# Namespace objects, semaphore declarations and the program entry point of the RG-LRU / sliding-window attention kernel

A Trainium2 kernel in raw Bass, reviewed for correctness before it was run.

## The reference

~~~python
import jax, jax.numpy as jnp
from jax import lax
import numpy as np
D_MODEL = 1024
BATCH = 1
SEQ = 2048
DEPTH = 2
DEC_BATCH = 1
DEC_SEQ = 64
PAST_LEN = 2048
CHUNK = 64
N_A_LAYERS = DEPTH // 2
N_B_LAYERS = DEPTH - N_A_LAYERS
D_RNN = D_MODEL
GATE_BLOCK = 256
N_GATE_BLOCKS = D_RNN // GATE_BLOCK
CONV_W = 4
LRU_C = 8.0
HEAD_DIM = 64
N_HEADS = D_MODEL // HEAD_DIM
N_KV = 2
GROUP = N_HEADS // N_KV
WINDOW = 128
WIN_CHUNKS = WINDOW // CHUNK
EPS = 1e-6
NEG = -1e30
kernel_name = "yoco_rglru_swa_sink_stream_step"
def _rmsnorm(x, g):
    xf = x.astype(jnp.float32)
    y = xf * lax.rsqrt(jnp.mean(xf * xf, axis=-1, keepdims=True) + EPS)
    return (y * g.astype(jnp.float32)).astype(x.dtype)
def _causal_conv(u, buf, w, b):
    t = u.shape[1]
    up = jnp.concatenate([buf.astype(u.dtype), u], axis=1)
    out = b
    for j in range(CONV_W):
        out = out + w[j] * up[:, j:j + t]
    return out, up[:, -(CONV_W - 1):]
def _block_diag(u, w, b):
    bsz, t, _ = u.shape
    ub = u.reshape(bsz, t, N_GATE_BLOCKS, GATE_BLOCK)
    return jnp.einsum('btnc,ncd->btnd', ub, w).reshape(bsz, t, D_RNN) + b
def _rglru(u, h0, w_gx, b_gx, w_ga, b_ga, lam):
    uf = u.astype(jnp.float32)
    i_t = jax.nn.sigmoid(_block_diag(u, w_gx, b_gx).astype(jnp.float32))
    r_t = jax.nn.sigmoid(_block_diag(u, w_ga, b_ga).astype(jnp.float32))
    log_a = LRU_C * r_t * jax.nn.log_sigmoid(lam.astype(jnp.float32))
    a = jnp.exp(log_a)
    mult = jnp.sqrt(-jnp.expm1(2.0 * log_a))
    bx = mult * i_t * uf
    bx = bx.at[:, 0].add(a[:, 0] * h0.astype(jnp.float32))
    def combine(l, r):
        return (l[0] * r[0], r[0] * l[1] + r[1])
    _, h = lax.associative_scan(combine, (a, bx), axis=1)
    return h, h[:, -1]
def _layer_a(x, conv_buf, h0, norm_g, w_in, cw, cb, w_gx, b_gx, w_ga, b_ga, lam, w_out):
    u = _rmsnorm(x, norm_g) @ w_in
    xb, gate = jnp.split(u, 2, axis=-1)
    xc, new_buf = _causal_conv(xb, conv_buf, cw, cb)
    h, h_last = _rglru(xc, h0, w_gx, b_gx, w_ga, b_ga, lam)
    y = (h * jax.nn.silu(gate.astype(jnp.float32))).astype(x.dtype) @ w_out
    return x + y, new_buf.astype(conv_buf.dtype), h_last.astype(h0.dtype)
def _shared_kv(x, norm_g, w_kv, k_norm):
    bsz, t, _ = x.shape
    kv = _rmsnorm(x, norm_g) @ w_kv
    k, v = jnp.split(kv, 2, axis=-1)
    k = _rmsnorm(k.reshape(bsz, t, N_KV, HEAD_DIM), k_norm)
    v = v.reshape(bsz, t, N_KV, HEAD_DIM)
    return k, v
def _sink_attention(q, k, v, sink, valid):
    s = jnp.einsum('bnqhgd,bnkhd->bnhgqk', q.astype(jnp.float32), k.astype(jnp.float32))
    s = s * (HEAD_DIM ** -0.5)
    s = jnp.where(valid[None, :, None, None, None, :], s, NEG)
    sk = sink.astype(jnp.float32).reshape(1, 1, N_KV, GROUP, 1, 1)
    m = jnp.maximum(jnp.max(s, axis=-1, keepdims=True), sk)
    p = jnp.exp(s - m)
    denom = jnp.sum(p, axis=-1, keepdims=True) + jnp.exp(sk - m)
    return jnp.einsum('bnhgqk,bnkhd->bnqhgd', p / denom, v.astype(jnp.float32))
def _band_attend(q, k, v, sink):
    bsz, s = q.shape[:2]
    nc = s // CHUNK
    qc = q.reshape(bsz, nc, CHUNK, N_KV, GROUP, HEAD_DIM)
    pad = ((0, 0), (WINDOW, 0), (0, 0), (0, 0))
    kp = jnp.pad(k, pad).reshape(bsz, nc + WIN_CHUNKS, CHUNK, N_KV, HEAD_DIM)
    vp = jnp.pad(v, pad).reshape(bsz, nc + WIN_CHUNKS, CHUNK, N_KV, HEAD_DIM)
    kb = jnp.concatenate([kp[:, j:j + nc] for j in range(WIN_CHUNKS + 1)], axis=2)
    vb = jnp.concatenate([vp[:, j:j + nc] for j in range(WIN_CHUNKS + 1)], axis=2)
    key_pos = (jnp.arange(nc)[:, None] * CHUNK
               + jnp.arange((WIN_CHUNKS + 1) * CHUNK)[None, :] - WINDOW)
    o = _sink_attention(qc, kb, vb, sink, key_pos >= 0)
    return o.reshape(bsz, s, N_HEADS * HEAD_DIM)
def _step_attend(q, k_all, v_all, sink):
    bsz, t = q.shape[:2]
    qc = q.reshape(bsz, 1, t, N_KV, GROUP, HEAD_DIM)
    valid = jnp.ones((1, k_all.shape[1]), dtype=bool)
    o = _sink_attention(qc, k_all[:, None], v_all[:, None], sink, valid)
    return o.reshape(bsz, t, N_HEADS * HEAD_DIM)
def _layer_b(x, k_att, v_att, is_prompt, norm_g, w_in, q_norm, sink, w_out):
    bsz, t, _ = x.shape
    u = _rmsnorm(x, norm_g) @ w_in
    q, gate = jnp.split(u, 2, axis=-1)
    q = _rmsnorm(q.reshape(bsz, t, N_HEADS, HEAD_DIM), q_norm)
    if is_prompt:
        o = _band_attend(q, k_att, v_att, sink)
    else:
        o = _step_attend(q, k_att, v_att, sink)
    y = (o * jax.nn.silu(gate.astype(jnp.float32))).astype(x.dtype) @ w_out
    return x + y
def _trunk(x, conv_state, h_state, k_cache, v_cache, is_prompt, params):
    (norm_a, w_in_a, conv_w, conv_b, w_gate_x, b_gate_x, w_gate_a, b_gate_a, lru_lambda,
     w_out_a, norm_kv, w_kv, k_norm, norm_b, w_in_b, q_norm, sinks, w_out_b) = params
    new_conv, new_h = [], []
    k_att = v_att = k_buf = v_buf = None
    for layer in range(DEPTH):
        if layer < N_A_LAYERS:
            i = layer
            x, cbuf, hl = _layer_a(x, conv_state[i], h_state[i], norm_a[i], w_in_a[i], conv_w[i],
                                   conv_b[i], w_gate_x[i], b_gate_x[i], w_gate_a[i], b_gate_a[i],
                                   lru_lambda[i], w_out_a[i])
            new_conv.append(cbuf)
            new_h.append(hl)
        else:
            if layer == N_A_LAYERS:
                k_new, v_new = _shared_kv(x, norm_kv, w_kv, k_norm)
                if is_prompt:
                    k_att, v_att = k_new, v_new
                else:
                    k_att = jnp.concatenate([k_cache.astype(k_new.dtype), k_new], axis=1)
                    v_att = jnp.concatenate([v_cache.astype(v_new.dtype), v_new], axis=1)
                k_buf, v_buf = k_att[:, -WINDOW:], v_att[:, -WINDOW:]
            j = layer - N_A_LAYERS
            x = _layer_b(x, k_att, v_att, is_prompt, norm_b[j], w_in_b[j], q_norm[j], sinks[j],
                         w_out_b[j])
    return x, jnp.stack(new_conv), jnp.stack(new_h), k_buf, v_buf
def setup_inputs(seed: int = 0) -> dict:
    key = jax.random.key(seed)
    ks = jax.random.split(key, 32)
    f32 = jnp.float32
    nrm = lambda k, shape, scale: jax.random.normal(k, shape, f32) * scale
    u = jax.random.uniform(ks[14], (N_A_LAYERS, D_RNN), f32, 0.9, 0.999)
    return {
        "x_prompt": nrm(ks[0], (BATCH, SEQ, D_MODEL), 1.0),
        "x_sample": nrm(ks[1], (DEC_BATCH, DEC_SEQ, D_MODEL), 1.0),
        "state_conv": nrm(ks[2], (N_A_LAYERS, DEC_BATCH, CONV_W - 1, D_RNN), 1.0),
        "state_rglru": nrm(ks[3], (N_A_LAYERS, DEC_BATCH, D_RNN), 0.5),
        "cache_k_win": nrm(ks[4], (DEC_BATCH, WINDOW, N_KV, HEAD_DIM), 1.0),
        "cache_v_win": nrm(ks[5], (DEC_BATCH, WINDOW, N_KV, HEAD_DIM), 1.0),
        "norm_a": 1.0 + nrm(ks[6], (N_A_LAYERS, D_MODEL), 0.02),
        "w_in_a": nrm(ks[7], (N_A_LAYERS, D_MODEL, 2 * D_RNN), D_MODEL ** -0.5),
        "conv_w": nrm(ks[8], (N_A_LAYERS, CONV_W, D_RNN), CONV_W ** -0.5),
        "conv_b": nrm(ks[9], (N_A_LAYERS, D_RNN), 0.02),
        "w_gate_x": nrm(ks[10], (N_A_LAYERS, N_GATE_BLOCKS, GATE_BLOCK, GATE_BLOCK), GATE_BLOCK ** -0.5),
        "b_gate_x": nrm(ks[11], (N_A_LAYERS, D_RNN), 0.02),
        "w_gate_a": nrm(ks[12], (N_A_LAYERS, N_GATE_BLOCKS, GATE_BLOCK, GATE_BLOCK), GATE_BLOCK ** -0.5),
        "b_gate_a": nrm(ks[13], (N_A_LAYERS, D_RNN), 0.02),
        "lru_lambda": jnp.log(u) - jnp.log1p(-u),
        "w_out_a": nrm(ks[15], (N_A_LAYERS, D_RNN, D_MODEL), D_RNN ** -0.5),
        "norm_kv": 1.0 + nrm(ks[16], (D_MODEL,), 0.02),
        "w_kv": nrm(ks[17], (D_MODEL, 2 * N_KV * HEAD_DIM), D_MODEL ** -0.5),
        "k_norm": 1.0 + nrm(ks[18], (HEAD_DIM,), 0.02),
        "norm_b": 1.0 + nrm(ks[19], (N_B_LAYERS, D_MODEL), 0.02),
        "w_in_b": nrm(ks[20], (N_B_LAYERS, D_MODEL, 2 * N_HEADS * HEAD_DIM), D_MODEL ** -0.5),
        "q_norm": 1.0 + nrm(ks[21], (N_B_LAYERS, HEAD_DIM), 0.02),
        "sinks": nrm(ks[22], (N_B_LAYERS, N_HEADS), 0.5),
        "w_out_b": nrm(ks[23], (N_B_LAYERS, N_HEADS * HEAD_DIM, D_MODEL), (N_HEADS * HEAD_DIM) ** -0.5),
    }
def reference(x_prompt, x_sample, state_conv, state_rglru, cache_k_win, cache_v_win,
              norm_a, w_in_a, conv_w, conv_b, w_gate_x, b_gate_x, w_gate_a, b_gate_a, lru_lambda,
              w_out_a, norm_kv, w_kv, k_norm, norm_b, w_in_b, q_norm, sinks, w_out_b):
    params = (norm_a, w_in_a, conv_w, conv_b, w_gate_x, b_gate_x, w_gate_a, b_gate_a, lru_lambda,
              w_out_a, norm_kv, w_kv, k_norm, norm_b, w_in_b, q_norm, sinks, w_out_b)
    bp = x_prompt.shape[0]
    conv0 = jnp.zeros((N_A_LAYERS, bp, CONV_W - 1, D_RNN), x_prompt.dtype)
    h0 = jnp.zeros((N_A_LAYERS, bp, D_RNN), x_prompt.dtype)
    y_prompt, conv_p, h_p, k_p, v_p = _trunk(x_prompt, conv0, h0, None, None, True, params)
    y_sample, conv_s, h_s, k_s, v_s = _trunk(x_sample, state_conv, state_rglru, cache_k_win,
                                             cache_v_win, False, params)
    return (y_prompt, y_sample, conv_p, h_p, k_p, v_p, conv_s, h_s, k_s, v_s)
_drawn_inputs = setup_inputs
def setup_inputs(seed=0):
    import zlib
    import numpy as np
    out = dict(_drawn_inputs(seed))
    spreads = {}
    factors = {'b_gate_x': 7.186,
     'b_gate_a': 8.0,
     'norm_kv': 2.853,
     'k_norm': 2.835,
     'norm_b': 8.0,
     'q_norm': 8.0,
     'sinks': 8.0}
    for name, (base, spread) in spreads.items():
        noise = np.random.default_rng([zlib.crc32(name.encode()), seed]).standard_normal(out[name].shape)
        drawn = base * np.exp(spread * noise) if base else spread * noise
        out[name] = __import__('jax').numpy.asarray(drawn.astype(out[name].dtype))
    for name, factor in factors.items():
        out[name] = (out[name] * factor).astype(out[name].dtype)
    return out
~~~

## The kernel before

This version passed the check below.

Parts that the change does not touch are left out, as marked.

~~~python
from contextlib import ExitStack
from types import SimpleNamespace
import concourse.bass as bass
from concourse import mybir
from concourse.alu_op_type import AluOpType as ALU
F32 = mybir.dt.float32
F32R = mybir.dt.float32r
ACT = mybir.ActivationFunctionType
AX = mybir.AxisListType
P = 128
D = 1024
NB = D // P
SAMPLE = 64
PROMPT = 2048
TOTAL = SAMPLE + PROMPT
WINDOW = 128
CHUNK = 64
HEAD = 64
CONV = 4
HALO = CONV - 1
EPS = 1e-6
PT = 352
PN = TOTAL // PT
RT = 264
RN = TOTAL // RT
AT = 256
AN = PROMPT // AT
NG = 4
SLOTS_A, SLOTS_B, SLOTS_C = 8, 6, 2
UNITS_IN_A, UNITS_GATE, UNITS_OUT_A, UNITS_KV = 16, 4, 8, 2
U_A1 = 0
U_GATE = U_A1 + UNITS_IN_A
U_OUT_A = U_GATE + UNITS_GATE
U_KV = U_OUT_A + UNITS_OUT_A
U_B1 = U_KV + UNITS_KV
U_OUT_B = U_B1 + 16
UNITS = U_OUT_B + 8
def need(eng, sem, value):
    if isinstance(value, int) and value <= 0:
        return
    eng.wait_ge(sem, value)
def run_steps(eng, first, end, last, body):
    for s in range(first):
        body(s, s % 2)
    with eng.Fori(0, (end - first) // 2) as i:
        body(i * 2 + first, 0)
        body(i * 2 + (first + 1), 1)
    for s in range(end, last):
        body(s, s % 2)
def known(s, low, high):
    return low <= s <= high if isinstance(s, int) else True
def cols(start, n):
    return bass.ds(start, n)
def build(nc, A):
    stack = ExitStack()
    with stack:
        def sem(name):
            return stack.enter_context(nc.semaphore(name))
        def sems(name, n):
            return [sem(f"{name}{i}") for i in range(n)]
        def tensors(where):
            def sb(name, shape, dt=F32):
                return where.enter_context(nc.sbuf_tensor(name, shape, dt))
            return sb
        sb = tensors(stack)
        w_hi_a = sb("w_hi_a", [P, SLOTS_A, D], F32R)
        w_lo_a = sb("w_lo_a", [P, SLOTS_A, D], F32R)
        raw = sb("w_raw", [P, 2, D])
        ones = sb("ones", [P, P])
        head_ones = sb("head_ones", [P, P])
        ident = sb("ident", [P, P])
        eps = sb("eps", [P, 1])
        vec = sb("vec", [P, 16, NB])
        sink = sb("sink", [P, 8])
        neg_sink = sb("neg_sink", [P, 8])
        kq_scale = sb("kq_scale", [P, 1])
        half_bias = sb("half_bias", [P, 2, NB])
        decay = sb("decay", [P, NB])
        neg_decay = sb("neg_decay", [P, NB])
        lw = sb("lw", [P, 6, NB])
        h_last = sb("h_last", [P, NB])
        h_sample = sb("h_sample", [P, NB])
        banks = [stack.enter_context(nc.psum_tensor(f"bank{i}", [P, 512], F32)) for i in range(4, 8)]
        s_banks = stack.enter_context(nc.psum_tensor("s_banks", [P, 4, 512], F32))
        bank = [s_banks[:, i, :] for i in range(4)] + [b[:, :] for b in banks]
        N_CONST = 2
        G_A, G_KV, G_B, B_X, B_A, LAM, CB, H0, KN, QN = range(10)
        CW = 10
        raw_loaded = sems("raw_loaded", 2)
        w_high = sem("w_high")
        w_split = sem("w_split")
        const_loaded = sem("const_loaded")
        const_made = sem("const_made")
        const_pool = sem("const_pool")
        lw_step = sem("lw_step")
        lw_act = sem("lw_act")
        phase_end = sem("phase_end")
        misc_stored = sem("misc_stored")
        mid = stack.enter_context(ExitStack())
        msb = tensors(mid)
        w_hi_b = msb("w_hi_b", [P, SLOTS_B, D], F32R)
        w_lo_b = msb("w_lo_b", [P, SLOTS_B, D], F32R)
        def slot(k, extra=None):
            if k < SLOTS_A:
                return w_hi_a[:, k, :], w_lo_a[:, k, :]
            if k < SLOTS_A + SLOTS_B:
                return w_hi_b[:, k - SLOTS_A, :], w_lo_b[:, k - SLOTS_A, :]
            return extra[0][:, k - SLOTS_A - SLOTS_B, :], extra[1][:, k - SLOTS_A - SLOTS_B, :]
        def project_memory(tag, heads):
            with ExitStack() as own:
                b = tensors(own)
                m = SimpleNamespace(tag=tag, heads=heads)
                m.extra = (b(f"{tag}_w_hi", [P, SLOTS_C, D], F32R), b(f"{tag}_w_lo", [P, SLOTS_C, D], F32R))
                m.x = b(f"{tag}_x", [P, 2 if heads else 4, PT])
                m.hi = [b(f"{tag}_hi{i}", [P, NB, PT], F32R) for i in range(2)]
                m.lo = [b(f"{tag}_lo{i}", [P, NB, PT], F32R) for i in range(2)]
                m.sq = b(f"{tag}_sq", [P, 1, PT])
                m.acc = b(f"{tag}_acc", [P, 1, PT])
                m.std = b(f"{tag}_std", [P, PT])
                m.rstd = b(f"{tag}_rstd", [P, PT])
                m.gate = b(f"{tag}_gate", [P, 1, PT])
                m.out = b(f"{tag}_out", [P, 2 if heads else 4, PT])
                if heads:
                    m.q = b(f"{tag}_q", [P, 2, PT])
                    m.q2 = b(f"{tag}_q2", [P, PT])
                    m.qstd = b(f"{tag}_qstd", [P, PT])
            for name in ("x_hi", "x_lo", "sq_done", "sq_added", "ms_done", "std_done", "rstd_done", "proj_done",
                         "evacuated", "silu_done", "q2_done", "qms_done", "qstd_done", "qrec_done", "q_normed"):
                m.__dict__[name] = sem(f"{tag}_{name}")
            m.x_loaded = sems(f"{tag}_x_loaded", m.x.shape[1])
            m.stored = sems(f"{tag}_stored", m.out.shape[1])
            return m
        a1 = project_memory("a1", False)
        a1.source, a1.dst, a1.unit, a1.gain, a1.phase = A["xT"], (A["xb"], A["sga"]), U_A1, G_A, 0
        with ExitStack() as own:
            b = tensors(own)
            r = SimpleNamespace()
            r.win = b("r_win", [P, 2, 2, RT + 2 * HALO])
            r.sg = b("r_sg", [P, 2, 2, RT])
            r.xc = b("r_xc", [P, 2, 2, RT])
            r.xc_hi = b("r_xc_hi", [P, 2, 2, RT], F32R)
            r.xc_lo = b("r_xc_lo", [P, 2, 2, RT], F32R)
            r.ti = b("r_ti", [P, 2, 2, RT])
            r.tr = b("r_tr", [P, 2, 2, RT])
            r.a = b("r_a", [P, 2, 2, RT])
            r.th = b("r_th", [P, 2, 2, RT])
            r.y_hi = [b(f"r_y_hi{i}", [P, NB, RT], F32R) for i in range(2)]
            r.y_lo = [b(f"r_y_lo{i}", [P, NB, RT], F32R) for i in range(2)]
            r.x1 = b("r_x1", [P, 2, RT])
            r.x1_hi = b("r_x1_hi", [P, 2, RT], F32R)
            r.x1_lo = b("r_x1_lo", [P, 2, RT], F32R)
            r.sq = b("r_sq", [P, 2, RT])
            r.acc = b("r_acc", [P, RT])
            r.std = b("r_std", [P, RT])
            r.rstd = b("r_rstd", [P, RT])
            r.k = b("r_k", [P, RT])
            r.v = b("r_v", [P, RT])
            r.k2 = b("r_k2", [P, RT])
        r.win_loaded, r.sg_loaded = sems("r_win_loaded", 2), sems("r_sg_loaded", 2)
        r.xres_loaded, r.x1_stored = sems("r_xres_loaded", 2), sems("r_x1_stored", 2)
        for name in ("conv_step", "xc_high", "xc_low", "gates_done", "gates_read", "decayed", "a2_done", "m2_done",
                     "ix_done", "mult_done", "bx_done", "scan_done", "h_kept", "y_done", "y_high", "y_low",
                     "out_done", "resid_done", "x1_high", "x1_low", "sq_done", "sq_added", "kv_mm", "ms_done",
                     "std_done", "rstd_done", "kv_read", "k2_done", "kms_done", "kstd_done", "krec_done", "k_done",
                     "v_stored", "k_stored", "halo_zero"):
            r.__dict__[name] = sem(f"r_{name}")
        b1 = project_memory("b1", True)
        b1.source, b1.dst, b1.unit, b1.gain, b1.phase = A["x1"], (A["qn"], A["sgb"]), U_B1, G_B, 2
        mid.close()
        with ExitStack() as own:
            b = tensors(own)
            m = SimpleNamespace()
            m.q = [b(f"m_q{i}", [P, AT // CHUNK, NB, CHUNK]) for i in range(2)]
            m.sg = [b(f"m_sg{i}", [P, NB, AT]) for i in range(2)]
            m.k = [b(f"m_k{i}", [P, 2, WINDOW + AT]) for i in range(2)]
            m.vt = [b(f"m_vt{i}", [P, WINDOW + AT]) for i in range(2)]
            m.v = [b(f"m_v{i}", [P, 5, P]) for i in range(2)]
            m.y_hi = [b(f"m_y_hi{i}", [P, NB, AT + SAMPLE], F32R) for i in range(2)]
            m.y_lo = [b(f"m_y_lo{i}", [P, NB, AT + SAMPLE], F32R) for i in range(2)]
            m.p = b("m_p", [P, 2, 4, 192])
            m.pt_a = b("m_pt_a", [P, 512])
            m.pt_b = b("m_pt_b", [P, 512])
            m.y = b("m_y", [P, 2, 4, CHUNK])
            m.xres = b("m_xres", [P, 2, AT + SAMPLE])
            m.out = b("m_out", [P, 2, AT + SAMPLE])
            m.nmax = b("m_nmax", [P, 2, 4])
            m.nm = b("m_nm", [P, 2, 4])
            m.sm = b("m_sm", [P, 2, 4])
            m.es = b("m_es", [P, 2, 4])
            m.den = b("m_den", [P, 2, 4])
            m.dsum = b("m_dsum", [P, 2, 4])
            m.rden = b("m_rden", [P, 2, 4])
        m.tile_loaded = sems("m_tile_loaded", 2)
        m.xres_loaded, m.stored = sems("m_xres_loaded", 2), sems("m_stored", 2)
        for name in ("k_scaled", "s_done", "max_done", "nm_done", "sm_done", "exp_done", "es_done", "dsum_done",
                     "rden_done", "p_done", "t_done", "pta_done", "ptb_done", "pv_done", "y_done", "y_high",
                     "y_low", "vt_done", "va_done", "vb_done", "out_done", "added", "p_zero", "v_zero"):
            m.__dict__[name] = sem(f"m_{name}")
        three = ((0, 0), (0, 1), (1, 0))
        def project_sync(eng, m):
            src = m.source.rearrange("(b p) t -> p b t", p=P)
            nx, no = m.x.shape[1], m.out.shape[1]
            def body(s, par):
                for j in range(2 * NB):
                    if known(s, 0, PN - 1) and j % 2 == 0:
                        blk = j // 2
                        need(eng, m.x_lo, 8 * s + blk + 1 - nx)
                        eng.dma_start(m.x[:, blk % nx, :], src[:, blk, cols(s * PT, PT)])\
                           .then_inc(m.x_loaded[blk % nx], 16)
                    if known(s, 1, PN):
                        t = s - 1
                        if j >= NB:
                            eng.wait_ge(m.silu_done, NB * t + j - NB + 1)
                        elif m.heads:
                            eng.wait_ge(m.q_normed, NB * t + j + 1)
                        else:
                            eng.wait_ge(m.evacuated, 2 * NB * t + j + 1)
                        dst = m.dst[j // NB].rearrange("(b p) t -> p b t", p=P)
                        eng.dma_start(dst[:, j % NB, cols(t * PT, PT)], m.out[:, j % no, :])\
                           .then_inc(m.stored[j % no], 16)
            run_steps(eng, 2, PN, PN + 1, body)
            for i in range(no):
                eng.wait_ge(m.stored[i], 16 * PN * 2 * NB // no)
            eng.sem_inc(phase_end, 1)
        def project_scalar(eng, m):
            nx, no = m.x.shape[1], m.out.shape[1]
            def input_block(s, par, blk):
                n = NB * s + blk
                eng.wait_ge(m.x_loaded[blk % nx], 16 * ((NB // nx) * s + blk // nx + 1))
                need(eng, m.sq_added, n)
                nc.scalar.activation(m.sq[:, 0, :], m.x[:, blk % nx, :], ACT.Square).then_inc(m.sq_done, 1)
                if blk == 0:
                    need(eng, m.proj_done, 2 * NB * (s - 1))
                nc.scalar.activation(m.hi[par][:, blk, :], m.x[:, blk % nx, :], ACT.Copy,
                                     scale=vec[:, m.gain, blk:blk + 1]).then_inc(m.x_hi, 1)
            def body(s, par):
                t = s - 1
                if known(s, 1, PN):
                    eng.wait_ge(m.ms_done, t + 1)
                    need(eng, m.rstd_done, t)
                    nc.scalar.activation(m.std[:, :], bank[4][:, 0:PT], ACT.Sqrt, scale=1.0 / D,
                                         bias=eps[:, 0:1]).then_inc(m.std_done, 1)
                for j in range(2 * NB):
                    if known(s, 1, PN):
                        if m.heads and j < NB:
                            eng.wait_ge(m.evacuated, 2 * NB * t + j + 1)
                            need(eng, m.qms_done, NB * t + j)
                            nc.scalar.activation(m.q2[:, :], m.q[:, j % 2, :], ACT.Square)\
                              .then_inc(m.q2_done, 1)
                        if m.heads and 1 <= j <= NB:
                            q = j - 1
                            eng.wait_ge(m.qms_done, NB * t + q + 1)
                            need(eng, m.q_normed, NB * t + q)
                            nc.scalar.activation(m.qstd[:, :], bank[5 + q % 2][:, 0:PT], ACT.Sqrt,
                                                 scale=1.0 / HEAD, bias=eps[:, 0:1]).then_inc(m.qstd_done, 1)
                        if j >= NB:
                            eng.wait_ge(m.evacuated, 2 * NB * t + j + 1)
                            need(eng, m.stored[j % no], 16 * ((2 * NB // no) * t + j // no))
                            nc.scalar.activation(m.out[:, j % no, :], m.gate[:, 0, :], ACT.Silu)\
                              .then_inc(m.silu_done, 1)
                    if known(s, 0, PN - 1) and j % 2 == 1:
                        input_block(s, par, j // 2)
# ... lines 263 to 266 left out
        def project_vector(eng, m):
            nx, no = m.x.shape[1], m.out.shape[1]
            def input_block(s, par, blk):
                n = NB * s + blk
                eng.wait_ge(m.x_hi, n + 1)
                nc.vector.scalar_tensor_tensor(out=m.lo[par][:, blk, :], in0=m.x[:, blk % nx, :],
                                               scalar=vec[:, m.gain, blk:blk + 1], in1=m.hi[par][:, blk, :].bitcast(F32),
                                               op0=ALU.mult, op1=ALU.subtract).then_inc(m.x_lo, 1)
                eng.wait_ge(m.sq_done, n + 1)
                if blk == 0:
                    need(eng, m.ms_done, s)
                    nc.vector.tensor_copy(m.acc[:, 0, :], m.sq[:, 0, :]).then_inc(m.sq_added, 1)
                else:
                    eng.wait_ge(m.sq_added, n)
                    nc.vector.tensor_tensor(m.acc[:, 0, :], m.acc[:, 0, :], m.sq[:, 0, :], ALU.add)\
                      .then_inc(m.sq_added, 1)
            def norm_head(t, q):
                eng.wait_ge(m.qstd_done, NB * t + q + 1)
                nc.vector.reciprocal(m.qstd[:, :], m.qstd[:, :]).then_inc(m.qrec_done, 1)
                eng.wait_ge(m.qrec_done, NB * t + q + 1)
                need(eng, m.stored[q % no], 16 * ((2 * NB // no) * t + q // no))
                nc.vector.tensor_tensor(m.out[:, q % no, :], m.q[:, q % 2, :], m.qstd[:, :], ALU.mult)\
                  .then_inc(m.q_normed, 1)
            def body(s, par):
                t = s - 1
                if known(s, 1, PN):
                    eng.wait_ge(m.std_done, t + 1)
                    need(eng, m.evacuated, 2 * NB * t)
                    nc.vector.reciprocal(m.rstd[:, :], m.std[:, :]).then_inc(m.rstd_done, 1)
                for j in range(2 * NB):
                    if known(s, 1, PN):
                        if m.heads and 2 <= j < NB + 2:
                            norm_head(t, j - 2)
                        eng.wait_ge(m.rstd_done, t + 1)
                        eng.wait_ge(m.proj_done, 2 * NB * t + j + 1)
                        if j >= NB:
                            need(eng, m.silu_done, NB * t + j - NB)
# ... lines 304 to 309 left out
                        if m.heads and 2 <= j < NB:
                            eng.wait_ge(m.q_normed, NB * t + j - 1)
                        nc.vector.tensor_tensor(dst, bank[j % 4][:, 0:PT], m.rstd[:, :], ALU.mult)\
                          .then_inc(m.evacuated, 1)
                    if known(s, 0, PN - 1) and j % 2 == 1:
                        input_block(s, par, j // 2)
            need(eng, phase_end, m.phase)
            run_steps(eng, 2, PN, PN + 1, body)
        def project_tensor(eng, m):
            def head_sum(t, q):
                eng.wait_ge(m.q2_done, NB * t + q + 1)
                need(eng, m.qstd_done, NB * t + q - 1)
                nc.tensor.matmul(bank[5 + q % 2][:, 0:PT], head_ones[:, :], m.q2[:, :], start=True, stop=True)\
                  .then_inc(m.qms_done, 1)
            def body(s, par):
                if not known(s, 1, PN):
                    return
                t, tp = s - 1, 1 - par
                eng.wait_ge(m.sq_added, NB * (t + 1))
                need(eng, m.std_done, t)
                nc.tensor.matmul(bank[4][:, 0:PT], ones[:, :], m.acc[:, 0, :], start=True, stop=True)\
                  .then_inc(m.ms_done, 1)
                eng.wait_ge(m.x_lo, NB * (t + 1))
                for j in range(2 * NB):
                    eng.wait_ge(w_split, m.unit + j + 1)
                    need(eng, m.evacuated, 2 * NB * t + j - 3)
                    w = slot(j, m.extra)
                    for n, (kt, (pw, px)) in enumerate((kt, q) for kt in range(NB) for q in three):
                        x = (m.hi, m.lo)[px][tp]
                        mm = nc.tensor.matmul(bank[j % 4][:, 0:PT], w[pw][:, kt * P:(kt + 1) * P], x[:, kt, :],
                                              start=(n == 0), stop=(n == 3 * NB - 1))
                    mm.then_inc(m.proj_done, 1)
                    if m.heads and 1 <= j <= NB:
                        head_sum(t, j - 1)
# ... lines 344 to 368 left out
        def recurrent_sync(eng):
            def body(s, par):
                for g in range(NG):
                    n, q = NG * s + g, g % 2
                    if known(s, 0, RN - 1):
                        need(eng, r.xc_high, n - 1)
                        if isinstance(s, int) and s == 0:
                            eng.wait_ge(r.halo_zero, 1)
                            eng.dma_start(r.win[:, q, :, 0:HALO], conv0[:, 2 * g:2 * g + 2, :])\
                               .then_inc(r.win_loaded[q], 16)
# ... lines 379 to 398 left out
                    if known(s, 2, RN + 1) and g == 2:
                        need(eng, r.kv_read, 2 * (s - 1))
                        eng.dma_start(A["v"][:, cols((s - 2) * RT, RT)], r.v[:, :]).then_inc(r.v_stored, 16)
                    if known(s, 3, RN + 1) and g == 0:
                        store_k(eng, s - 3)
            def store_k(eng, t):
                need(eng, r.k_done, t + 1)
                eng.dma_start(A["k"][:, cols(t * RT, RT)], r.k[:, :]).then_inc(r.k_stored, 16)
            eng.wait_ge(phase_end, 1)
            eng.dma_start(A["conv_sample"], A["xb"][:, SAMPLE - HALO:SAMPLE]).then_inc(misc_stored, 16)
# ... lines 409 to 418 left out
            store_k(eng, RN - 1)
            eng.wait_ge(r.h_kept, NG * RN)
            eng.dma_start(A["h_prompt"], h_last[:, :]).then_inc(misc_stored, 16)
            eng.dma_start(A["h_sample"], h_sample[:, :]).then_inc(misc_stored, 16)
            eng.wait_ge(misc_stored, 64)
            eng.wait_ge(r.v_stored, 16 * RN)
            eng.wait_ge(r.k_stored, 16 * RN)
            for i in range(2):
                eng.wait_ge(r.x1_stored[i], 16 * RN * NB // 2)
# ... lines 428 to 430 left out
        def recurrent_vector(eng):
            def conv(s, g):
# ... lines 433 to 438 left out
                for tap in range(CONV):
                    if tap:
                        eng.wait_ge(r.conv_step, conv_base(s, g) + per * tap)
                    for blk in range(2):
                        c = 2 * g + blk
                        for w0, o, width in parts:
# ... lines 445 to 449 left out
                            else:
                                i = nc.vector.scalar_tensor_tensor(out=out, in0=x, scalar=vec[:, CW + tap, c:c + 1],
                                                                   in1=out, op0=ALU.mult, op1=ALU.add)
                            i.then_inc(r.conv_step, 1)
                eng.wait_ge(r.conv_step, conv_base(s, g) + per * CONV)
                need(eng, r.gates_done, 4 * (n - 1))
                nc.vector.tensor_copy(r.xc_hi[:, q, :, :], r.xc[:, q, :, :]).then_inc(r.xc_high, 1)
            def conv_base(s, g):
                if isinstance(s, int) and s == 0:
                    return 16 * g
                return 64 + 32 * (s - 1) + 8 * g
            def prepare(s, g):
                n, q = NG * s + g, g % 2
                eng.wait_ge(r.a2_done, n + 1)
                nc.vector.scalar_tensor_tensor(out=r.th[:, q, :, :], in0=r.tr[:, q, :, :], scalar=1.0,
                                               in1=r.th[:, q, :, :], op0=ALU.add, op1=ALU.mult).then_inc(r.m2_done, 1)
                nc.vector.scalar_tensor_tensor(out=r.ti[:, q, :, :], in0=r.ti[:, q, :, :], scalar=1.0,
                                               in1=r.xc[:, q, :, :], op0=ALU.add, op1=ALU.mult).then_inc(r.ix_done, 1)
            def scan(s, g):
                n, q = NG * s + g, g % 2
                first = isinstance(s, int) and s == 0
                eng.wait_ge(r.bx_done, n + 1)
                need(eng, r.h_kept, n - NG + 1)
                for blk in range(2):
# ... lines 474 to 711 left out
        LAST = AN + 1
# ... lines 713 to 879 left out
        def attention_vector(eng):
# ... lines 881 to 905 left out
            def normalise(s, par, i):
                u, q = unit_of(s, i), i % 2
                eng.wait_ge(m.exp_done, 4 * u + 4)
                eng.wait_ge(m.es_done, u + 1)
                nc.vector.tensor_tensor(m.dsum[:, q, :], m.den[:, q, :], m.es[:, q, :], ALU.add).then_inc(m.dsum_done, 1)
                eng.wait_ge(m.dsum_done, u + 1)
                nc.vector.reciprocal(m.rden[:, q, :], m.dsum[:, q, :]).then_inc(m.rden_done, 1)
                eng.wait_ge(m.rden_done, u + 1)
                for k in range(4):
                    op = nc.vector.tensor_scalar(m.p[:, q, k, :], m.p[:, q, k, :], m.rden[:, q, k:k + 1], None, ALU.mult)
                op.then_inc(m.p_done, 1)
            def read_pt_b(s, i):
                u = unit_of(s, i)
                eng.wait_ge(m.t_done, u + 1)
                need(eng, m.pv_done, u)
                nc.vector.tensor_copy(m.pt_b[HEAD:P, :], bank[5][HEAD:P, :]).then_inc(m.ptb_done, 1)
            def read_v(s, par):
                pairs = 2 if isinstance(s, int) and s == 0 else 5
                eng.wait_ge(m.vt_done, s + 1)
                nc.vector.tensor_copy(m.v[par][:, pairs - 1, :], bank[5][:, 0:P]).then_inc(m.vb_done, 1)
            def gate(s, par, i):
                u, (j, n), q = unit_of(s, i), divmod(i, 2), i % 2
                eng.wait_ge(m.pv_done, u + 1)
                need(eng, m.y_low, u - 1)
                c0 = j * CHUNK
                nc.vector.tensor_tensor(m.y[:, q, :, :], bank[6][:, 0:AT].rearrange("p (b t) -> p b t", b=4),
                                        m.sg[par][:, 4 * n:4 * n + 4, c0:c0 + CHUNK], ALU.mult).then_inc(m.y_done, 1)
                eng.wait_ge(m.y_done, u + 1)
                dst = y_part(m.y_hi, s, par, i)
                nc.vector.tensor_copy(dst, m.y[:, q, :, :]).then_inc(m.y_high, 1)
            def add(ts, blk, width):
                nth, q = NB * (ts - 1) + blk, blk % 2
                eng.wait_ge(m.out_done, nth + 1)
                eng.wait_ge(m.xres_loaded[q], residual_count(ts, blk))
                each = 2 if isinstance(ts, int) and ts == AN else 1
                need(eng, m.stored[q], 16 * (4 * (ts - 1) + each * (blk // 2)))
                nc.vector.tensor_tensor(m.out[:, q, 0:width], bank[7][:, 0:width], m.xres[:, q, 0:width], ALU.add)\
                  .then_inc(m.added, 1)
            def body(s, par):
                for i in range(units(s)):
# ... lines 946 to 959 left out
            eng.wait_ge(phase_end, 3)
            nc.vector.memset(m.vt[1][:, 0:WINDOW], 0.0).then_inc(m.v_zero, 1)
            run_attention(eng, body)
            s, par = LAST, LAST % 2
# ... lines 964 to 978 left out
        def attention_scalar(eng):
            def store(ts, blk, width):
                nth = NB * (ts - 1) + blk
                eng.wait_ge(m.added, nth + 1)
                eng.dma_start(y_dst[:, blk, cols((ts - 1) * AT + SAMPLE, AT)], m.out[:, blk % 2, 0:AT])\
                   .then_inc(m.stored[blk % 2], 16)
                if width > AT:
                    eng.dma_start(y_dst[:, blk, 0:SAMPLE], m.out[:, blk % 2, AT:width]).then_inc(m.stored[blk % 2], 16)
            def exps(s, i):
                u, q = unit_of(s, i), i % 2
                v0 = valid(s, i)
                eng.wait_ge(m.nm_done, u + 1)
                need(eng, m.t_done, u - 1)
                if v0 and i < 2:
                    eng.wait_ge(m.p_zero, i + 1)
                for e in range(2):
                    for bp in range(2):
                        k = 2 * e + bp
                        nc.scalar.activation(m.p[:, q, k, v0:192],
                                             s_banks[:, 2 * q + e, bp * 192 + v0:(bp + 1) * 192], ACT.Exp,
                                             bias=m.nm[:, q, k:k + 1], accum_out=m.den[:, q, k:k + 1])\
                          .then_inc(m.exp_done, 1)
                eng.wait_ge(m.sm_done, u + 1)
                nc.scalar.activation(m.es[:, q, :], m.sm[:, q, :], ACT.Exp).then_inc(m.es_done, 1)
            def read_pt_a(s, i):
                u = unit_of(s, i)
                eng.wait_ge(m.t_done, u + 1)
                need(eng, m.pv_done, u)
                nc.scalar.activation(m.pt_a[:, :], bank[4][:, :], ACT.Copy).then_inc(m.pta_done, 1)
            def read_v(s, par):
                n = 1 if isinstance(s, int) and s == 0 else 4
                eng.wait_ge(m.vt_done, s + 1)
                nc.scalar.activation(m.v[par][:, 0:n, :], bank[4][:, 0:n * P].rearrange("p (a b) -> p a b", a=n),
                                     ACT.Copy).then_inc(m.va_done, 1)
            def body(s, par):
                for i in range(units(s)):
# ... lines 1015 to 1031 left out
        def attention_gpsimd(eng):
            def low(s, par, i):
                u, q = unit_of(s, i), i % 2
                eng.wait_ge(m.y_high, u + 1)
                nc.gpsimd.tensor_tensor(y_part(m.y_lo, s, par, i), m.y[:, q, :, :],
                                        y_part(m.y_hi, s, par, i).bitcast(F32), ALU.subtract).then_inc(m.y_low, 1)
            eng.wait_ge(phase_end, 3)
            run_attention(eng, lambda s, par: [low(s, par, i) for i in range(units(s))])
        LW_TERMS = 8
        LW_STEPS = 5 + 2 * LW_TERMS + 4
# ... lines 1042 to 1059 left out
        def _(eng):
# ... lines 1061 to 1068 left out
            for u in range(U_GATE, U_B1):
                eng.wait_ge(a1.proj_done, 2 * NB * (PN - 1) + (u - U_GATE) + 1)
                split_unit(eng, u, slot(u - U_GATE))
            recurrent_gpsimd(eng)
            for u in range(U_B1, U_OUT_B):
                k = u - U_B1
                if k < UNITS_GATE:
                    eng.wait_ge(r.gates_done, 4 * NG * RN)
                elif k < UNITS_GATE + UNITS_OUT_A:
                    eng.wait_ge(r.out_done, NB * (RN - 1) + k - UNITS_GATE + 1)
                elif k < SLOTS_A + SLOTS_B:
                    eng.wait_ge(r.kv_mm, NB * RN)
                else:
                    eng.wait_ge(phase_end, 2)
                split_unit(eng, u, slot(k, b1.extra))
            for u in range(U_OUT_B, UNITS):
                eng.wait_ge(b1.proj_done, 2 * NB * (PN - 1) + (u - U_OUT_B) + 1)
                split_unit(eng, u, slot(u - U_OUT_B))
            attention_gpsimd(eng)
# ... lines 1088 to 1133 left out
            project_vector(eng, a1)
            recurrent_vector(eng)
            project_vector(eng, b1)
            attention_vector(eng)
        @block.tensor
        def _(eng):
            project_tensor(eng, a1)
            recurrent_tensor(eng)
            project_tensor(eng, b1)
            attention_tensor(eng)
INPUTS = {"xT": (D, TOTAL), "conv0": (D, HALO), "k0": (P, WINDOW), "v0": (P, WINDOW),
          "weights": (UNITS, P, D), "vec": (P, 16, NB), "sinks": (P, 8)}
OUTPUTS = {"yT": (D, TOTAL), "conv_prompt": (D, HALO), "conv_sample": (D, HALO), "h_prompt": (P, NB),
           "h_sample": (P, NB), "k_prompt": (P, WINDOW), "v_prompt": (P, WINDOW), "k_sample": (P, WINDOW),
           "v_sample": (P, WINDOW)}
SCRATCH = {"xb": (D, TOTAL), "sga": (D, TOTAL), "x1": (D, TOTAL), "qn": (D, TOTAL), "sgb": (D, TOTAL),
           "k": (P, TOTAL), "v": (P, TOTAL)}
def layout(inputs):
    import numpy as np
    g = {k: np.asarray(v) for k, v in inputs.items()}
    def columns(w):
        n = w.shape[1] // P
        return w.reshape(NB, P, n, P).transpose(2, 1, 0, 3).reshape(n, P, D)
    gates = np.stack([g["w_gate_x"][0], g["w_gate_a"][0]], 1)
    gates = gates.reshape(NG, 2, 2, P, 2 * P).transpose(0, 3, 1, 2, 4).reshape(NG, P, D)
    weights = np.concatenate([columns(g["w_in_a"][0]), gates, columns(g["w_out_a"][0]), columns(g["w_kv"]),
                              columns(g["w_in_b"][0]), columns(g["w_out_b"][0])], 0)
    def blocks(v):
        return v.reshape(NB, P).T
    def heads(v):
        return np.tile(np.tile(v, 2)[:, None], (1, NB))
    vec = np.stack([blocks(g["norm_a"][0]), blocks(g["norm_kv"]), blocks(g["norm_b"][0]), blocks(g["b_gate_x"][0]),
                    blocks(g["b_gate_a"][0]), blocks(g["lru_lambda"][0]), blocks(g["conv_b"][0]),
                    blocks(g["state_rglru"][0, 0]), heads(g["k_norm"]), heads(g["q_norm"][0])]
                   + [blocks(g["conv_w"][0, j]) for j in range(CONV)] + [blocks(g["norm_a"][0])] * 2, 1)
    sinks = g["sinks"][0].reshape(2, 2, 2, 2).transpose(2, 0, 3, 1).reshape(2, 8)
    return {
        "xT": np.ascontiguousarray(np.concatenate([g["x_sample"][0], g["x_prompt"][0]], 0).T),
        "conv0": np.ascontiguousarray(g["state_conv"][0, 0].T),
        "k0": np.ascontiguousarray(g["cache_k_win"][0].reshape(WINDOW, P).T),
        "v0": np.ascontiguousarray(g["cache_v_win"][0].reshape(WINDOW, P).T),
        "weights": np.ascontiguousarray(weights),
        "vec": np.ascontiguousarray(vec),
        "sinks": np.ascontiguousarray(np.repeat(sinks, HEAD, 0)),
    }
def program():
    import concourse.bacc as bacc
    nc = bacc.Bacc("TRN2", target_bir_lowering=False, num_devices=1)
    aps = {}
    for kind, group in (("ExternalInput", INPUTS), ("ExternalOutput", OUTPUTS), ("Internal", SCRATCH)):
        for name, shape in group.items():
            aps[name] = nc.dram_tensor(f"{name}_dram", shape, F32, kind=kind).ap()
    build(nc, aps)
    return nc
def kernel(**inputs):
    import numpy as np
    from concourse.bass_utils import run_bass_kernel_spmd
    arrays = layout(inputs)
    nc = program()
    result = run_bass_kernel_spmd(nc, [{f"{k}_dram": v for k, v in arrays.items()}], core_ids=[0]).results[0]
    o = {k: np.asarray(result[f"{k}_dram"]) for k in OUTPUTS}
    y = np.ascontiguousarray(o["yT"].T)
    def rows(a):
        return np.ascontiguousarray(a.T)[None, None]
    def state(a):
        return np.ascontiguousarray(a.T).reshape(1, 1, D)
    def window(a):
        return np.ascontiguousarray(a.T).reshape(1, WINDOW, 2, HEAD)
    return (y[None, SAMPLE:], y[None, :SAMPLE], rows(o["conv_prompt"]), state(o["h_prompt"]),
            window(o["k_prompt"]), window(o["v_prompt"]), rows(o["conv_sample"]), state(o["h_sample"]),
            window(o["k_sample"]), window(o["v_sample"]))
~~~

## The change

The change replaces `SimpleNamespace` with a small local class `Parts`. It spells out every semaphore of the projection, recurrent and attention phases as a plain attribute assignment instead of filling `__dict__` from a list of names. `program` now receives the `nc` object and only declares DRAM tensors and builds into it, while `kernel` creates the `Bacc`. The emitted instruction streams, memory layout and synchronisation are meant to stay as they were.

~~~diff
--- before.py
+++ after.py
@@ -1,6 +1,5 @@
 from contextlib import ExitStack
-from types import SimpleNamespace
 import concourse.bass as bass
 from concourse import mybir
 from concourse.alu_op_type import AluOpType as ALU
 F32 = mybir.dt.float32
@@ -34,8 +33,10 @@
 U_KV = U_OUT_A + UNITS_OUT_A
 U_B1 = U_KV + UNITS_KV
 U_OUT_B = U_B1 + 16
 UNITS = U_OUT_B + 8
+class Parts:
+    pass
 def need(eng, sem, value):
     if isinstance(value, int) and value <= 0:
         return
     eng.wait_ge(sem, value)
@@ -108,9 +109,10 @@
             return extra[0][:, k - SLOTS_A - SLOTS_B, :], extra[1][:, k - SLOTS_A - SLOTS_B, :]
         def project_memory(tag, heads):
             with ExitStack() as own:
                 b = tensors(own)
-                m = SimpleNamespace(tag=tag, heads=heads)
+                m = Parts()
+                m.tag, m.heads = tag, heads
                 m.extra = (b(f"{tag}_w_hi", [P, SLOTS_C, D], F32R), b(f"{tag}_w_lo", [P, SLOTS_C, D], F32R))
                 m.x = b(f"{tag}_x", [P, 2 if heads else 4, PT])
                 m.hi = [b(f"{tag}_hi{i}", [P, NB, PT], F32R) for i in range(2)]
                 m.lo = [b(f"{tag}_lo{i}", [P, NB, PT], F32R) for i in range(2)]
@@ -123,19 +125,31 @@
                 if heads:
                     m.q = b(f"{tag}_q", [P, 2, PT])
                     m.q2 = b(f"{tag}_q2", [P, PT])
                     m.qstd = b(f"{tag}_qstd", [P, PT])
-            for name in ("x_hi", "x_lo", "sq_done", "sq_added", "ms_done", "std_done", "rstd_done", "proj_done",
-                         "evacuated", "silu_done", "q2_done", "qms_done", "qstd_done", "qrec_done", "q_normed"):
-                m.__dict__[name] = sem(f"{tag}_{name}")
+            m.x_hi = sem(f"{tag}_x_hi")
+            m.x_lo = sem(f"{tag}_x_lo")
+            m.sq_done = sem(f"{tag}_sq_done")
+            m.sq_added = sem(f"{tag}_sq_added")
+            m.ms_done = sem(f"{tag}_ms_done")
+            m.std_done = sem(f"{tag}_std_done")
+            m.rstd_done = sem(f"{tag}_rstd_done")
+            m.proj_done = sem(f"{tag}_proj_done")
+            m.evacuated = sem(f"{tag}_evacuated")
+            m.silu_done = sem(f"{tag}_silu_done")
+            m.q2_done = sem(f"{tag}_q2_done")
+            m.qms_done = sem(f"{tag}_qms_done")
+            m.qstd_done = sem(f"{tag}_qstd_done")
+            m.qrec_done = sem(f"{tag}_qrec_done")
+            m.q_normed = sem(f"{tag}_q_normed")
             m.x_loaded = sems(f"{tag}_x_loaded", m.x.shape[1])
             m.stored = sems(f"{tag}_stored", m.out.shape[1])
             return m
         a1 = project_memory("a1", False)
         a1.source, a1.dst, a1.unit, a1.gain, a1.phase = A["xT"], (A["xb"], A["sga"]), U_A1, G_A, 0
         with ExitStack() as own:
             b = tensors(own)
-            r = SimpleNamespace()
+            r = Parts()
             r.win = b("r_win", [P, 2, 2, RT + 2 * HALO])
             r.sg = b("r_sg", [P, 2, 2, RT])
             r.xc = b("r_xc", [P, 2, 2, RT])
             r.xc_hi = b("r_xc_hi", [P, 2, 2, RT], F32R)
@@ -157,20 +171,49 @@
             r.v = b("r_v", [P, RT])
             r.k2 = b("r_k2", [P, RT])
         r.win_loaded, r.sg_loaded = sems("r_win_loaded", 2), sems("r_sg_loaded", 2)
         r.xres_loaded, r.x1_stored = sems("r_xres_loaded", 2), sems("r_x1_stored", 2)
-        for name in ("conv_step", "xc_high", "xc_low", "gates_done", "gates_read", "decayed", "a2_done", "m2_done",
-                     "ix_done", "mult_done", "bx_done", "scan_done", "h_kept", "y_done", "y_high", "y_low",
-                     "out_done", "resid_done", "x1_high", "x1_low", "sq_done", "sq_added", "kv_mm", "ms_done",
-                     "std_done", "rstd_done", "kv_read", "k2_done", "kms_done", "kstd_done", "krec_done", "k_done",
-                     "v_stored", "k_stored", "halo_zero"):
-            r.__dict__[name] = sem(f"r_{name}")
+        r.conv_step = sem("r_conv_step")
+        r.xc_high = sem("r_xc_high")
+        r.xc_low = sem("r_xc_low")
+        r.gates_done = sem("r_gates_done")
+        r.gates_read = sem("r_gates_read")
+        r.decayed = sem("r_decayed")
+        r.a2_done = sem("r_a2_done")
+        r.m2_done = sem("r_m2_done")
+        r.ix_done = sem("r_ix_done")
+        r.mult_done = sem("r_mult_done")
+        r.bx_done = sem("r_bx_done")
+        r.scan_done = sem("r_scan_done")
+        r.h_kept = sem("r_h_kept")
+        r.y_done = sem("r_y_done")
+        r.y_high = sem("r_y_high")
+        r.y_low = sem("r_y_low")
+        r.out_done = sem("r_out_done")
+        r.resid_done = sem("r_resid_done")
+        r.x1_high = sem("r_x1_high")
+        r.x1_low = sem("r_x1_low")
+        r.sq_done = sem("r_sq_done")
+        r.sq_added = sem("r_sq_added")
+        r.kv_mm = sem("r_kv_mm")
+        r.ms_done = sem("r_ms_done")
+        r.std_done = sem("r_std_done")
+        r.rstd_done = sem("r_rstd_done")
+        r.kv_read = sem("r_kv_read")
+        r.k2_done = sem("r_k2_done")
+        r.kms_done = sem("r_kms_done")
+        r.kstd_done = sem("r_kstd_done")
+        r.krec_done = sem("r_krec_done")
+        r.k_done = sem("r_k_done")
+        r.v_stored = sem("r_v_stored")
+        r.k_stored = sem("r_k_stored")
+        r.halo_zero = sem("r_halo_zero")
         b1 = project_memory("b1", True)
         b1.source, b1.dst, b1.unit, b1.gain, b1.phase = A["x1"], (A["qn"], A["sgb"]), U_B1, G_B, 2
         mid.close()
         with ExitStack() as own:
             b = tensors(own)
-            m = SimpleNamespace()
+            m = Parts()
             m.q = [b(f"m_q{i}", [P, AT // CHUNK, NB, CHUNK]) for i in range(2)]
             m.sg = [b(f"m_sg{i}", [P, NB, AT]) for i in range(2)]
             m.k = [b(f"m_k{i}", [P, 2, WINDOW + AT]) for i in range(2)]
             m.vt = [b(f"m_vt{i}", [P, WINDOW + AT]) for i in range(2)]
@@ -191,12 +234,32 @@
             m.dsum = b("m_dsum", [P, 2, 4])
             m.rden = b("m_rden", [P, 2, 4])
         m.tile_loaded = sems("m_tile_loaded", 2)
         m.xres_loaded, m.stored = sems("m_xres_loaded", 2), sems("m_stored", 2)
-        for name in ("k_scaled", "s_done", "max_done", "nm_done", "sm_done", "exp_done", "es_done", "dsum_done",
-                     "rden_done", "p_done", "t_done", "pta_done", "ptb_done", "pv_done", "y_done", "y_high",
-                     "y_low", "vt_done", "va_done", "vb_done", "out_done", "added", "p_zero", "v_zero"):
-            m.__dict__[name] = sem(f"m_{name}")
+        m.k_scaled = sem("m_k_scaled")
+        m.s_done = sem("m_s_done")
+        m.max_done = sem("m_max_done")
+        m.nm_done = sem("m_nm_done")
+        m.sm_done = sem("m_sm_done")
+        m.exp_done = sem("m_exp_done")
+        m.es_done = sem("m_es_done")
+        m.dsum_done = sem("m_dsum_done")
+        m.rden_done = sem("m_rden_done")
+        m.p_done = sem("m_p_done")
+        m.t_done = sem("m_t_done")
+        m.pta_done = sem("m_pta_done")
+        m.ptb_done = sem("m_ptb_done")
+        m.pv_done = sem("m_pv_done")
+        m.y_done = sem("m_y_done")
+        m.y_high = sem("m_y_high")
+        m.y_low = sem("m_y_low")
+        m.vt_done = sem("m_vt_done")
+        m.va_done = sem("m_va_done")
+        m.vb_done = sem("m_vb_done")
+        m.out_done = sem("m_out_done")
+        m.added = sem("m_added")
+        m.p_zero = sem("m_p_zero")
+        m.v_zero = sem("m_v_zero")
         three = ((0, 0), (0, 1), (1, 0))
         def project_sync(eng, m):
             src = m.source.rearrange("(b p) t -> p b t", p=P)
             nx, no = m.x.shape[1], m.out.shape[1]
@@ -1175,22 +1238,21 @@
         "weights": np.ascontiguousarray(weights),
         "vec": np.ascontiguousarray(vec),
         "sinks": np.ascontiguousarray(np.repeat(sinks, HEAD, 0)),
     }
-def program():
-    import concourse.bacc as bacc
-    nc = bacc.Bacc("TRN2", target_bir_lowering=False, num_devices=1)
+def program(nc):
     aps = {}
     for kind, group in (("ExternalInput", INPUTS), ("ExternalOutput", OUTPUTS), ("Internal", SCRATCH)):
         for name, shape in group.items():
             aps[name] = nc.dram_tensor(f"{name}_dram", shape, F32, kind=kind).ap()
     build(nc, aps)
-    return nc
 def kernel(**inputs):
     import numpy as np
+    import concourse.bacc as bacc
     from concourse.bass_utils import run_bass_kernel_spmd
     arrays = layout(inputs)
-    nc = program()
+    nc = bacc.Bacc("TRN2", target_bir_lowering=False, num_devices=1)
+    program(nc)
     result = run_bass_kernel_spmd(nc, [{f"{k}_dram": v for k, v in arrays.items()}], core_ids=[0]).results[0]
     o = {k: np.asarray(result[f"{k}_dram"]) for k in OUTPUTS}
     y = np.ascontiguousarray(o["yT"].T)
     def rows(a):
~~~

## The check

The check is the build for the chip, then a run in the instruction-level simulator with its race detector on. The run must end, and the outputs must be finite and agree with the reference within bounds. The ways it can end:

A. it passes
B. a data race: two accesses to the same memory (SBUF, PSUM or DRAM) that nothing orders, a PSUM bank conflict among them
C. a semaphore race: a wait that different increments can meet, or an increment or clear that is not ordered with a wait and can change what the wait sees
D. deadlock or hang: instructions wait on each other for ever, whether the build finds the cycle, the simulator stops, or the run times out
E. NaN or inf turns up in an output or on the way
F. wrong values: finite, but they differ from the reference by more than the check allows
G. a read of memory that was never written or still holds another tile's data, or an access out of bounds
H. the build refuses the kernel: no space, an operand or instruction that the hardware rules do not allow, or a check of the builder such as low-precision accumulation
I. the chip stops the program with an error

## The review, before the run

The edit touches only build-time Python. The question is whether it changes any emitted instruction, address or semaphore. Three things could: a dropped or misspelled semaphore, two attributes sharing one handle, or a changed allocation order.

**Projection semaphores (`a1`, `b1`).** The old tuple has 15 names, `x_hi` to `q_normed`. The new block has 15 assignments in the same order, each with a matching string, such as `m.qrec_done = sem(f"{tag}_qrec_done")`. The `tag` prefix remains, so `a1` and `b1` get separate handles. The per-slot arrays `x_loaded` and `stored` are still sized from `m.x.shape[1]` and `m.out.shape[1]`: 4 and 4 for `a1`, 2 and 2 for `b1`.

**Recurrent semaphores (`r`).** There are 35 names before and 35 after, compared one by one from `conv_step` to `halo_zero`. The near-twins were checked for crossed strings and none are crossed: `k2_done`/`kms_done`/`kstd_done`/`krec_done`/`k_done`, `y_high`/`y_low`, `x1_high`/`x1_low` and `xc_high`/`xc_low`. `r_sq_done`, `r_ms_done` and `r_std_done` keep their prefix, so they do not alias the projection ones.

**Attention semaphores (`m`).** There are 24 before and 24 after, from `k_scaled` to `v_zero`. `pta_done`/`ptb_done`, `va_done`/`vb_done` and `p_zero`/`v_zero` each have their own string.

**Semaphore budget.** The visible total is 11 shared, 23 for `a1`, 43 for `r`, 19 for `b1` and 30 for `m`, or 126. This equals the count before and is below the 256 per core that the Trainium skill's overview gives. Creation order is unchanged, so even an order-dependent numbering would be identical.

**Counts of increments against waits.** No `then_inc`, `wait_ge` or `need` line changes. With `PN` = 6, `RN` = 8 and `AN` = 8 every wait value is the same expression as before. For example, `16 * PN * 2 * NB // no` is 384 per store semaphore for `a1`: 96 stores over 4 slots is 24 stores of 16 each.

**SBUF and PSUM.** Tensors are allocated through the same `b(...)` calls in the same order. `own` still closes on leaving its `with`, and `mid.close()` still follows the creation of `b1`. Overlays between phases, and the `phase_end` waits that separate them, are therefore the same. Bank declarations and matmul `start`/`stop` flags are untouched.

**`Parts` against `SimpleNamespace`.** `SimpleNamespace(tag=tag, heads=heads)` becomes `m.tag, m.heads = tag, heads`, set before any engine function reads `m.heads`. Instances of a plain class accept arbitrary attributes, and no class-level state is shared between `a1`, `r`, `b1` and `m`. The later `a1.source, a1.dst, ...` assignments still work. `Parts` is at module level above `build` and does not collide with the local `parts` in `conv`.

**Removed import.** The three visible uses of `SimpleNamespace` are all replaced. A fourth use in omitted code would raise a `NameError`. The omitted ranges shown lie mostly in engine bodies and setup that follow the namespaces already built, so this is unlikely.

**Entry point.** `kernel` imports `bacc`, makes `nc` with the same arguments, calls `program(nc)` and passes `nc` on. Dropping `return nc` is harmless because `kernel` holds the object. DRAM tensor names are unchanged, so the `f"{k}_dram"` input map still matches.

**Numerics and layout.** `layout`, the output reshaping and all arithmetic are unchanged, so results should match the passing version.

The place deserving least trust is the changed signature of `program`: a caller that still used `program()` would fail before building. The only caller in the file is `kernel`, which was updated.

Chances: A 96%, B 0.5%, C 0.5%, D 0.5%, E 0.2%, F 0.5%, G 0.3%, H 1.3%, I 0.2%.

Forecast: A

## The result

The version passed the check.

## Which parts matter

Each of these was run through the same check:

- the change without its part at lines 161 to 166 (from `for name in ("conv_step", "xc_high", "xc_low", "gates_done", "gates_re`) of the kernel before: passed the check

## Why

The change passes because, in every printed line, it makes the same semaphores and tensors in the same order and changes no instruction. The version before it passed the check. What had to hold is that each attribute name still reaches its own semaphore, that the tensors keep their places, and that the entry point still builds.

**One handle per name.** The old loops ran `m.__dict__[name] = sem(f"{tag}_{name}")` and its two siblings. The new lines make one `sem(...)` call per attribute, with the same strings: 15 for each projection, 35 for `r`, 24 for the attention `m`. With the arrays and the shared ones the printed code makes 126, as before.

Separate handles carry weight. In `gate`, the vector engine runs `need(eng, m.y_low, u - 1)` before it overwrites `m.y[:, q, :, :]`, with `q = i % 2`. That wait holds it until GpSimd's `low` has finished unit u-2, the last user of that half. If `m.y_low` and `m.y_high` had been bound to one handle, the `y_high` increments of units 0 to u-1 alone would bring it to u. The wait could then be met before GpSimd had read unit u-2, which would leave that read and the new write to `m.y` unordered. Such a slip was not run.

**No name lost.** The wait and increment lines were not edited and still read `m.qrec_done`, `r.halo_zero` and the rest. A dropped line would leave an attribute missing, and Python would stop the first time an engine body read it during the build. That was not run either.

**The `r` list.** One run tests this part. With the old loop kept at lines 161 to 166 and the rest of the change in place, the check also passed. So the explicit recurrent list and the loop do the same work as far as the check can tell. It also shows that a `Parts` object takes writes through `r.__dict__[name]` as well as plain assignment.

**The class.** `m.tag, m.heads = tag, heads` replaces the constructor arguments and stands before every use of `m.heads` in the engine functions. `Parts` has an empty body, so `a1`, `r`, `b1` and `m` share no attribute through the class. A mutable value placed on the class instead of the instance could have been shared between phases; there is none.

**Memory overlays.** The `b(...)` calls, the `with ExitStack() as own` blocks and `mid.close()` keep their places. The phases reuse the same SBUF as before, behind the unchanged waits on `phase_end`. Moving `mid.close()` or a tensor line across a block could have moved an overlay; the diff moves no such line.

**Entry point.** `kernel` now runs `nc = bacc.Bacc("TRN2", target_bir_lowering=False, num_devices=1)` and then `program(nc)`. The DRAM names and the input map are unchanged. Dropping `return nc` loses nothing, because `kernel` already holds the object. Forgetting to move the `bacc` import into `kernel` would have raised a `NameError`; the import was moved.

**Not settled.** Only the `r` list was tried separately. The projection list, the attention list, the class and the new `program` signature were run only together. Neither run compares the two instruction streams directly; that they are identical is read from the code.

## On a chip

The pass says nothing new about a chip: the change touches only Python that runs at build time, so whatever the simulator left open for the earlier version stays open. This rests on the printed diff; no chip run is shown.

## The review in hindsight

The forecast was right. The deciding step was the opening one, which said that the edit "touches only build-time Python" and named three ways it could still matter: a dropped or misspelled semaphore, two attributes sharing one handle, and a changed allocation order. The review then closed each by counting 15, 35 and 24 names and by following `own` and `mid.close()`.

It left two doubts, a further use of `SimpleNamespace` in left-out lines and a caller that still used `program()`. The pass answers both, at least for the code that the check executes.

One refinement: the review looked for crossed strings among near-twin names, and rightly found none. A handle is tied to the attribute by its own `sem(...)` call, so, as far as the printed `sem` helper shows, exchanging two distinct strings would have exchanged labels and not handles. One handle bound to two attributes, which the review also listed, is the more dangerous slip.

## What to carry to other kernels

When a loop that fills a namespace is unrolled into plain assignments, compare the two lists name by name and check that every attribute still gets its own semaphore, in the same order as before. Then check that tensor allocations and the closing of their scopes have not moved and that every changed function signature has its callers updated. Check also that no wait, increment or operand line changed. The earlier version's pass then counts as evidence for the new one, not as proof, and the new version still has to be run.
